# A change to a kernel

A Trainium2 kernel in Tile. Each change is traced through the code before it is run; then its result is given, and at the end why.

## The inputs

From the reference program:

~~~python
D_MODEL = 1024
BATCH = 1
SEQ = 512
DEPTH = 2
HEAD_DIM = 64
ATTN_Q_HEADS = D_MODEL // (2 * HEAD_DIM)
ATTN_KV_HEADS = max(1, ATTN_Q_HEADS // 4)
RET_HEADS = D_MODEL // (2 * HEAD_DIM)
ATTN_WIDTH = ATTN_Q_HEADS * HEAD_DIM
KV_WIDTH = ATTN_KV_HEADS * HEAD_DIM
RET_WIDTH = RET_HEADS * HEAD_DIM
MIX_WIDTH = ATTN_WIDTH + RET_WIDTH
IN_SPLITS = (ATTN_WIDTH,
             ATTN_WIDTH + KV_WIDTH,
             ATTN_WIDTH + 2 * KV_WIDTH,
             ATTN_WIDTH + 2 * KV_WIDTH + RET_WIDTH,
             ATTN_WIDTH + 2 * KV_WIDTH + 2 * RET_WIDTH,
             ATTN_WIDTH + 2 * KV_WIDTH + 3 * RET_WIDTH)
IN_WIDTH = ATTN_WIDTH + 2 * KV_WIDTH + 4 * RET_WIDTH
WINDOW = 128
ATTN_BLOCK = 128
RET_CHUNK = 128
ROPE_THETA = 10000.0
RET_THETA = 10000.0
D_FF = ((8 * D_MODEL // 3 + 127) // 128) * 128
LN_EPS = 1e-5
GN_EPS = 1e-6
DEEPNORM_ALPHA = (2 * DEPTH) ** 0.25
DEEPNORM_BETA = (8 * DEPTH) ** -0.25
_drawn_inputs = setup_inputs
def setup_inputs(seed: int = 0) -> dict:
    key = jax.random.key(seed)
    ks = jax.random.split(key, 16)
    f32 = jnp.float32
    x = jax.random.normal(ks[0], (BATCH, SEQ, D_MODEL), f32)
    col_scale = jnp.concatenate([
        jnp.ones((ATTN_WIDTH + KV_WIDTH,), f32),
        jnp.full((KV_WIDTH,), DEEPNORM_BETA, f32),
        jnp.ones((2 * RET_WIDTH,), f32),
        jnp.full((RET_WIDTH,), DEEPNORM_BETA, f32),
        jnp.ones((RET_WIDTH,), f32)])
    w_in = jax.random.normal(ks[1], (DEPTH, D_MODEL, IN_WIDTH), f32) * (D_MODEL ** -0.5) * col_scale
    w_out = jax.random.normal(ks[2], (DEPTH, MIX_WIDTH, D_MODEL), f32) * (MIX_WIDTH ** -0.5) * DEEPNORM_BETA
    attn_sinks = 0.5 * jax.random.normal(ks[3], (DEPTH, ATTN_Q_HEADS), f32)
    ffn1_w_gu = jax.random.normal(ks[4], (DEPTH, D_MODEL, 2 * D_FF), f32) * (D_MODEL ** -0.5) * DEEPNORM_BETA
    ffn1_w_down = jax.random.normal(ks[5], (DEPTH, D_FF, D_MODEL), f32) * (D_FF ** -0.5) * DEEPNORM_BETA
    ffn2_w_gu = jax.random.normal(ks[6], (DEPTH, D_MODEL, 2 * D_FF), f32) * (D_MODEL ** -0.5) * DEEPNORM_BETA
    ffn2_w_down = jax.random.normal(ks[7], (DEPTH, D_FF, D_MODEL), f32) * (D_FF ** -0.5) * DEEPNORM_BETA
    ln1_g = 1.0 + 0.02 * jax.random.normal(ks[8], (DEPTH, D_MODEL), f32)
    ln1_b = 0.02 * jax.random.normal(ks[9], (DEPTH, D_MODEL), f32)
    ln2_g = 1.0 + 0.02 * jax.random.normal(ks[10], (DEPTH, D_MODEL), f32)
    ln2_b = 0.02 * jax.random.normal(ks[11], (DEPTH, D_MODEL), f32)
    ln3_g = 1.0 + 0.02 * jax.random.normal(ks[12], (DEPTH, D_MODEL), f32)
    ln3_b = 0.02 * jax.random.normal(ks[13], (DEPTH, D_MODEL), f32)
    return {"x": x, "w_in": w_in, "w_out": w_out, "attn_sinks": attn_sinks,
            "ffn1_w_gu": ffn1_w_gu, "ffn1_w_down": ffn1_w_down,
            "ffn2_w_gu": ffn2_w_gu, "ffn2_w_down": ffn2_w_down,
            "ln1_g": ln1_g, "ln1_b": ln1_b, "ln2_g": ln2_g, "ln2_b": ln2_b,
            "ln3_g": ln3_g, "ln3_b": ln3_b}
def setup_inputs(seed=0):
    import zlib
    import numpy as np
    out = dict(_drawn_inputs(seed))
    spreads = {}
    factors = {}
    for name, (base, spread) in spreads.items():
        noise = np.random.default_rng([zlib.crc32(name.encode()), seed]).standard_normal(out[name].shape)
        drawn = base * np.exp(spread * noise) if base else spread * noise
        out[name] = __import__('jax').numpy.asarray(drawn.astype(out[name].dtype))
    for name, factor in factors.items():
        out[name] = (out[name] * factor).astype(out[name].dtype)
    return out
~~~

## The kernel

This version passes the check below.

~~~python
import math
from contextlib import ExitStack
import concourse.bass as bass
from concourse import mybir
from concourse.masks import make_identity
F32 = mybir.dt.float32
F32R = mybir.dt.float32r
AF = mybir.ActivationFunctionType
ALU = mybir.AluOpType
AX = mybir.AxisListType
PSUM = bass.MemoryType.PSUM
DEPTH = 2
SEQ = 512
D = 1024
DFF = 2816
P = 128
KC = D // P
NFP = DFF // 256
NF = DFF // P
NT = SEQ // P
HD = 64
ALPHA = (2 * DEPTH) ** 0.25
LN_EPS = 1e-5
GN_EPS = 1e-6
SCALE = HD ** -0.5
TAIL = 4
UBUFS = 6
LOOK = 6
DELAY = (4, 3, 9, 9)
QA, KA, VA, QR, KR, VR, GR = 0, 512, 640, 768, 1280, 1792, 2304
NOSYNC = mybir.DependencyInfo(mybir.DependencyClass.NoSync, mybir.DependencyReason.DATA)
class Weights:
    def __init__(self, T, items):
        self.T, self.items = T, items
        self.emitted = self.taken = self.out = 0
        self.ready = []
        self.raws, self.nraw = {}, 0
    def pump(self):
        while self.emitted < len(self.items) and self.emitted < self.taken + LOOK:
            raw, load, pool, cut = self.items[self.emitted]
            if pool is None and self.out >= UBUFS:
                return
            self.load(raw, load)
            for r2, l2, _, _ in self.items[self.emitted + 1 :]:
                if r2 != raw:
                    self.load(r2, l2)
                    break
            if pool is None:
                self.out += 1
                hi, lo = self.T.units()
            else:
                hi, lo = pool()
            self.ready.append(cut(self.raws[raw], hi, lo))
            self.emitted += 1
    def load(self, raw, fn):
        if raw not in self.raws:
            self.raws[raw] = fn()
    def get(self):
        self.pump()
        self.taken += 1
        return self.ready.pop(0)
    def done(self, n=1):
        self.out -= n
        self.pump()
class Trunk:
    def __init__(self, tc, ctx):
        self.tc, self.nc = tc, tc.nc
        self.n = 0
        self.now = 0
        self.tasks = []
        nc = self.nc
        self.base = ctx.enter_context(tc.tile_pool(name="base", bufs=1))
        self.rawp = ctx.enter_context(tc.tile_pool(name="rawp", bufs=2))
        self.unit = ctx.enter_context(tc.tile_pool(name="unit", bufs=UBUFS))
        self.small = ctx.enter_context(tc.tile_pool(name="small", bufs=4))
        self.psum = ctx.enter_context(tc.tile_pool(name="psum", bufs=8, space=PSUM))
        self.ident = self.base.tile([P, P], F32, name="ident")
        make_identity(nc, self.ident)
        self.mhalf = self.base.tile([P, 8], F32, name="mhalf")
        nc.vector.memset(self.mhalf, -0.5)
        self.xh = self.base.tile([P, KC, SEQ], F32R, name="xh")
        self.xl = self.base.tile([P, KC, SEQ], F32R, name="xl")
        self.Y = self.base.tile([P, NT, D], F32, name="Y")
    def spawn(self, gen, delay=0):
        task = [self.now + delay, gen]
        self.tasks.append(task)
        return task
    def run(self, task):
        w = next(task[1], None)
        if w is None:
            self.tasks.remove(task)
            return False
        task[0] = self.now + w
        return True
    def step(self):
        self.now += 1
        for task in list(self.tasks):
            while task in self.tasks and task[0] <= self.now:
                self.run(task)
    def finish(self, tasks):
        for task in tasks:
            while task in self.tasks:
                self.run(task)
    def nm(self, s):
        self.n += 1
        return f"{s}_{self.n}"
    def ps(self):
        return self.psum.tile([P, 512], F32, tag="ps", name=self.nm("ps"))
    def raw(self):
        return self.rawp.tile([P, 2048], F32, tag="raw", name=self.nm("raw"))
    def units(self, pool=None, tag="u", bufs=None):
        pool = pool or self.unit
        kw = {} if bufs is None else {"bufs": bufs}
        hi = pool.tile([P, 1024], F32R, tag=tag + "h", name=self.nm("uh"), **kw)
        lo = pool.tile([P, 1024], F32R, tag=tag + "l", name=self.nm("ul"), **kw)
        return hi, lo
    def split(self, hi, lo, src):
        self.nc.scalar.copy(hi, src)
        self.nc.vector.tensor_sub(lo, src, hi.bitcast(F32))
    def mm3(self, out, a, b, start, stop):
        (ah, al), (bh, bl) = a, b
        mm = self.nc.tensor.matmul
        mm(out, ah, bh, start=start, stop=False)
        mm(out, ah, bl, start=False, stop=False)
        mm(out, al, bh, start=False, stop=stop)
    def chain(self, ins, prev):
        if prev is not None:
            self.tc.add_manual_dep(ins.ins, prev.ins.name, NOSYNC, reason="bank order")
        return ins
    def cols_item(self, w, c0, key):
        def load():
            v = self.raw().rearrange("p (k c) -> p k c", k=KC)
            self.nc.sync.dma_start(v, w[:, c0 : c0 + 256].rearrange("(k p) c -> p k c", p=P))
            return v
        def cut(c):
            def go(v, hi, lo):
                hv, lv = (t.rearrange("p (k c) -> p k c", k=KC) for t in (hi, lo))
                self.split(hv, lv, v[:, :, c * P : (c + 1) * P])
                return hv, lv
            return go
        return [(key, load, None, cut(c)) for c in range(2)]
    def pair_item(self, w, c0, key):
        load = self.cols_item(w, c0, key)[0][1]
        def cut(c):
            def go(v, hi, lo):
                r = v[:, :, c * P : (c + 1) * P].rearrange("p k (h i e) -> p k h i e", h=2, e=2)
                h5, l5 = (t.rearrange("p (k h e i) -> p k h e i", k=KC, h=2, e=2) for t in (hi, lo))
                for e in range(2):
                    self.split(h5[:, :, :, e, :], l5[:, :, :, e, :], r[:, :, :, :, e])
                return [t.rearrange("p (k c) -> p k c", k=KC) for t in (hi, lo)]
            return go
        return [(key, load, None, cut(c)) for c in range(2)]
    def heads_item(self, w, cp, key):
        def load():
            v = self.raw().rearrange("p (k v e) -> p k v e", k=KC, v=2)
            for kv in range(2):
                c0 = QA + kv * 256 + cp * P
                self.nc.sync.dma_start(v[:, :, kv, :], w[:, c0 : c0 + P].rearrange("(k p) c -> p k c", p=P))
            return v
        def cut(c):
            def go(v, hi, lo):
                h4, l4 = (t.rearrange("p (k v e) -> p k v e", k=KC, v=2) for t in (hi, lo))
                self.split(h4, l4, v[:, :, :, c * HD : (c + 1) * HD])
                return [t.rearrange("p (k c) -> p k c", k=KC) for t in (hi, lo)]
            return go
        return [(key, load, None, cut(c)) for c in range(2)]
    def wide_item(self, w, c0, kh, key):
        def load():
            v = self.raw().rearrange("p (k c) -> p k c", k=4)
            self.nc.sync.dma_start(v, w[kh * 512 : (kh + 1) * 512, c0 : c0 + 512].rearrange("(k p) c -> p k c", p=P))
            return v
        def cut(j):
            def go(v, hi, lo):
                hv, lv = (t.rearrange("p (k c) -> p k c", k=2) for t in (hi, lo))
                self.split(hv, lv, v[:, 2 * j : 2 * j + 2, :])
                return hv, lv
            return go
        return [(key, load, None, cut(j)) for j in range(2)]
    def rows_item(self, w, r0, key, pools):
        def load():
            v = self.raw().rearrange("p (c n) -> p c n", c=2)
            self.nc.sync.dma_start(v, w[r0 : r0 + 256, :].rearrange("(c p) n -> p c n", p=P))
            return v
        def cut(c):
            def go(v, hi, lo):
                self.split(hi, lo, v[:, c, :])
                return hi, lo
            return go
        return [(key, load, pools[c], cut(c)) for c in range(2)]
    def ffn_items(self, gu, down, key):
        items = []
        for fp in range(NFP):
            a = self.cols_item(gu, fp * 256, (key, "a", fp))
            u = self.cols_item(gu, DFF + fp * 256, (key, "u", fp))
            items += a + u
        for fp in range(NFP):
            late = [self.tail_units if fp * 2 + c >= NF - TAIL else None for c in range(2)]
            items += self.rows_item(down, fp * 256, (key, "d", fp), late)
        return items
    def mix_items(self, w_in, w_out, key):
        items = self.cols_item(w_in, KA, (key, "kv"))
        for cp in range(2):
            items += self.heads_item(w_in, cp, (key, "q", cp))
        for kh in range(2):
            items += self.wide_item(w_in, VR, kh, (key, "vr", kh))
        for pp in range(2):
            k = self.pair_item(w_in, KR + pp * 256, (key, "kr", pp))
            q = self.pair_item(w_in, QR + pp * 256, (key, "qr", pp))
            items += k + q
        for kh in range(2):
            items += self.wide_item(w_in, GR, kh, (key, "gr", kh))
        for j in range(4):
            items += self.rows_item(w_out, j * 256, (key, "o", j), [self.out_units if j < 2 else None] * 2)
        return items
    def proj(self, out, u, t0, t1):
        hv, lv = u
        for k in range(KC):
            self.mm3(out, (hv[:, k, :], lv[:, k, :]),
                     (self.xh[:, k, t0:t1], self.xl[:, k, t0:t1]), k == 0, k == KC - 1)
            if k == KC - 1 or (k == KC // 2 - 1 and t1 - t0 == SEQ):
                yield
    def projs(self, *args):
        for _ in self.proj(*args):
            self.step()
    def proj_tok(self, out, us, t):
        ts = slice(t * P, (t + 1) * P)
        for k in range(KC):
            hv, lv = us[k // 2]
            self.mm3(out, (self.xh[:, k, ts], self.xl[:, k, ts]), (hv[:, k % 2, :], lv[:, k % 2, :]),
                     k == 0, k == KC - 1)
            if k % 4 == 3:
                self.step()
    def to_xT(self, src, t, c0, dst=None):
        nc = self.nc
        xh, xl = dst or (self.xh, self.xl)
        b = self.ps()
        for c in range(4):
            nc.tensor.transpose(b[:, c * P : (c + 1) * P], src[:, c * P : (c + 1) * P], self.ident)
        bv = b.rearrange("p (c t) -> p c t", c=4)
        ts = slice(t * P, (t + 1) * P)
        self.split(xh[:, c0 : c0 + 4, ts], xl[:, c0 : c0 + 4, ts], bv)
    def y_to_xT(self, t):
        self.to_xT(self.Y[:, t, :512], t, 0)
        self.to_xT(self.Y[:, t, 512:], t, 4)
        yield 0
    def load_ln(self, pool, g, b, tag="ln"):
        gb = pool.tile([P, 2, D], F32, tag=tag, name=self.nm("ln"))
        self.nc.sync.dma_start(gb[:, 0, :], g.partition_broadcast(P))
        self.nc.sync.dma_start(gb[:, 1, :], b.partition_broadcast(P))
        return gb[:, 0, :], gb[:, 1, :]
    def norm(self, t, halves, gb, out=None, delay=4):
        nc = self.nc
        g, b = gb
        y = self.Y[:, t, :]
        st = self.small.tile([P, 2, 6], F32, tag="st", name=self.nm("st"))
        for h in range(2):
            hs = slice(h * 512, (h + 1) * 512)
            nc.vector.scalar_tensor_tensor(out=y[:, hs], in0=y[:, hs], scalar=ALPHA, in1=halves[h],
                                           op0=ALU.mult, op1=ALU.add)
            nc.vector.bn_stats(out=st[:, h, :], in_=y[:, hs])
        mv = self.small.tile([P, 2], F32, tag="mv", name=self.nm("mv"))
        nc.vector.bn_aggr(out=mv, in_=st)
        ve = self.small.tile([P, 1], F32, tag="ve", name=self.nm("ve"))
        nc.vector.tensor_scalar_add(ve, mv[:, 1:2], LN_EPS)
        rs = self.small.tile([P, 1], F32, tag="rs", name=self.nm("rs"))
        nc.gpsimd.tensor_tensor(out=rs, in0=ve, in1=self.mhalf[:, 0:1], op=ALU.pow)
        nc.vector.scalar_tensor_tensor(out=y, in0=y, scalar=mv[:, 0:1], in1=g, op0=ALU.subtract, op1=ALU.mult)
        parts = [slice(0, D)] if out is None else [slice(0, 512), slice(512, D)]
        for hs in parts:
            nc.vector.scalar_tensor_tensor(out=y[:, hs], in0=y[:, hs], scalar=rs, in1=b[:, hs],
                                           op0=ALU.mult, op1=ALU.add)
            if out is not None:
                nc.sync.dma_start(out[t * P : (t + 1) * P, hs], y[:, hs])
        if out is None:
            self.pend.append(self.spawn(self.y_to_xT(t), delay))
    def tail_units(self):
        return self.units(self.fpool, "tl", TAIL)
    def ffn(self, g, b, out=None):
        nc, tc, W = self.nc, self.tc, self.W
        with ExitStack() as ctx:
            hpool = ctx.enter_context(tc.tile_pool(name=self.nm("ffnh"), bufs=1))
            pool = ctx.enter_context(tc.tile_pool(name=self.nm("ffn"), bufs=1))
            self.fpool = pool
            hT = hpool.tile([P, NF, SEQ], F32, name=self.nm("hT"))
            def gate(f, a, u, t0, t1):
                sa = pool.tile([P, 512], F32, tag="sa", name=self.nm("sa"), bufs=3)
                nc.scalar.activation(sa[:, : t1 - t0], a[:, : t1 - t0], AF.Silu)
                nc.vector.scalar_tensor_tensor(out=hT[:, f, t0:t1], in0=u[:, : t1 - t0], scalar=0.5,
                                               in1=sa[:, : t1 - t0], op0=ALU.mult, op1=ALU.mult)
            def glu(au, f, t0, t1):
                a, u = self.ps(), self.ps()
                self.projs(a[:, : t1 - t0], au[0], t0, t1)
                self.projs(u[:, : t1 - t0], au[1], t0, t1)
                gate(f, a, u, t0, t1)
            for fp in range(NFP):
                if fp == 0:
                    us = [W.get() for _ in range(6)]
                    au = [(us[0], us[2]), (us[1], us[3])]
                    self.finish(self.pend[:2])
                    more = []
                    for t0 in (0, 256):
                        for c in range(2):
                            glu(au[c], c, t0, t0 + 256)
                            if t0:
                                W.done(2)
                        self.finish(self.pend[2:])
                        self.pend = []
                        more.append(self.ps())
                        self.projs(more[-1][:, :256], us[4], t0, t0 + 256)
                    W.done()
                    continue
                if fp == 1:
                    a1, u0 = us[5], W.get()
                    for i in range(2):
                        t0 = i * 256
                        u = self.ps()
                        self.projs(u[:, :256], u0, t0, t0 + 256)
                        gate(2, more[i], u, t0, t0 + 256)
                    W.done()
                    u1 = W.get()
                    glu((a1, u1), 3, 0, SEQ)
                    W.done(2)
                    continue
                a0, a1, u0 = W.get(), W.get(), W.get()
                glu((a0, u0), fp * 2, 0, SEQ)
                W.done(2)
                u1 = W.get()
                glu((a1, u1), fp * 2 + 1, 0, SEQ)
                W.done(2)
                if fp == NFP // 2:
                    gb = self.load_ln(pool, g, b)
            acc = [[self.ps() for _ in range(2)] for _ in range(NT)]
            def halves():
                for f in range(NF):
                    hh = pool.tile([P, 512], F32R, tag="hh", name=self.nm("hh"), bufs=TAIL)
                    hl = pool.tile([P, 512], F32R, tag="hl", name=self.nm("hl"), bufs=TAIL)
                    self.split(hh, hl, hT[:, f, :])
                    yield hh, hl
            def down(f, u, h, t, q):
                ts = slice(t * P, (t + 1) * P)
                hs = slice(q * 512, (q + 1) * 512)
                self.mm3(acc[t][q], (h[0][:, ts], h[1][:, ts]), (u[0][:, hs], u[1][:, hs]), f == 0, f == NF - 1)
            split = halves()
            ahead = [next(split), next(split)]
            for f in range(NF - TAIL):
                u, h = W.get(), ahead.pop(0)
                ahead.append(next(split))
                for t in range(NT):
                    for q in range(2):
                        down(f, u, h, t, q)
                    if t % 2:
                        self.step()
                W.done()
            ahead += list(split)
            us = [W.get() for _ in range(TAIL)]
            self.pend = []
            for t in range(NT):
                for q in range(2):
                    for i in range(TAIL):
                        down(NF - TAIL + i, us[i], ahead[i], t, q)
                    self.step()
                self.norm(t, acc[t], gb, out, DELAY[t])
    def big(self, shape, dt=F32):
        return self.mpool.tile(shape, dt, tag="t4k", name=self.nm("b"), bufs=8)
    def out_units(self):
        return self.big([P, 1024], F32R), self.big([P, 1024], F32R)
    def tmp(self, tag, bufs):
        return self.cpool.tile([P, 512], F32, tag=tag, name=self.nm(tag), bufs=bufs)
    def mixer(self, sinks, cst, g, b):
        nc, tc, W = self.nc, self.tc, self.W
        with ExitStack() as ctx:
            cp = self.cpool = ctx.enter_context(tc.tile_pool(name=self.nm("mixc"), bufs=1))
            pool = self.mpool = ctx.enter_context(tc.tile_pool(name=self.nm("mix"), bufs=1))
            self.c = {}
            c = self.c
            def const(name, tag=None):
                ap = cst[name]
                c[name] = cp.tile(list(ap.shape), F32, tag=tag or name, name=self.nm(name))
                nc.sync.dma_start(c[name], ap)
            const("ropeC", "cos")
            const("ropeS", "sin")
            for name in ("band", "causal", "diag", "rsc"):
                const(name)
            sk = c["sk"] = cp.tile([P, 8], F32, name=self.nm("sk"))
            nc.sync.dma_start(sk, sinks.partition_broadcast(P))
            c["nsk"] = cp.tile([P, 8], F32, name=self.nm("nsk"))
            nc.vector.tensor_scalar_mul(c["nsk"], sk, -1.0)
            self.kT = self.tmp("qk", 6)
            vaT = self.tmp("pt", 4)
            self.va = cp.tile([P, NT, P], F32, name=self.nm("va"))
            self.qT = [self.big([P, 2, SEQ]) for _ in range(2)]
            self.O = pool.tile([P, NT, 512], F32, name=self.nm("O"))
            yah = pool.tile([P, 4, SEQ], F32R, name=self.nm("yah"))
            yal = pool.tile([P, 4, SEQ], F32R, name=self.nm("yal"))
            self.ya = (yah, yal)
            vr = self.vr = pool.tile([P, NT, 512], F32, tag="vr", name=self.nm("vr"))
            def emit_T(kind, u, t0, t1):
                n = t1 - t0
                b_ = self.ps()
                self.projs(b_[:, :n], u, t0, t1)
                C, S = c["ropeC"][:, t0:t1], c["ropeS"][:, t0:t1]
                if kind == "k":
                    self.rotate(self.kT[:, t0:t1], b_, C, S, n)
                elif kind == "v":
                    nc.scalar.copy(vaT[:, t0:t1], b_[:, :n])
                else:
                    self.rotate(self.qT[kind // 2][:, kind % 2, t0:t1], b_, C, S, n)
            first = [(kind, W.get()) for kind in ("k", "v", 0, 1, 2)]
            self.finish(self.pend[:2])
            for kind, u in first:
                if kind == 2:
                    self.finish(self.pend[2:])
                emit_T(kind, u, 0, 256)
            self.pend = []
            for kind, u in first:
                emit_T(kind, u, 256, SEQ)
                W.done()
            emit_T(3, W.get(), 0, SEQ)
            W.done()
            const("retC", "cos")
            const("retS", "sin")
            b_ = self.ps()
            for n in range(NT):
                nc.tensor.transpose(b_[:, n * P : (n + 1) * P], vaT[:, n * P : (n + 1) * P], self.ident)
            nc.vector.tensor_copy(self.va, b_.rearrange("p (n c) -> p n c", n=NT))
            att, ret = [], []
            us = [W.get() for _ in range(4)]
            for t in range(NT):
                acc = self.ps()
                self.proj_tok(acc, us, t)
                if t == 0:
                    for n in range(NT):
                        rec = {"left": 2}
                        for kv in range(2):
                            att.append(self.spawn(self.attention(n, kv, rec), 2 * (2 * n + kv)))
                nc.scalar.copy(vr[:, t, :], acc)
            W.done(4)
            for pp in range(2):
                kq = [[None, None], [None, None]]
                for i in range(2):
                    for cc in range(2):
                        b_ = self.ps()
                        self.projs(b_, W.get(), 0, SEQ)
                        W.done()
                        dst = self.tmp("qk", 6)
                        self.rotate(dst, b_, c["retC"], c["retS"], SEQ)
                        kq[cc][i] = dst
                        if i:
                            ret.append(self.spawn(self.retention(pp * 2 + cc, kq[cc][1], kq[cc][0]), 2))
            us = [W.get() for _ in range(4)]
            gates = []
            for t in range(NT):
                acc = self.ps()
                self.proj_tok(acc, us, t)
                sg = self.tmp("pt", 4)
                nc.scalar.activation(sg, acc, AF.Silu)
                gates.append(sg)
                if t == 2:
                    self.finish(att)
                    self.finish(ret)
                    gb = self.load_ln(pool, g, b, "vr")
            W.done(4)
            def gated(t):
                nc.vector.tensor_mul(gates[t], gates[t], self.O[:, t, :])
                yield 0
                self.to_xT(gates[t], t, 0)
            gd = [self.spawn(gated(0), 0)]
            self.finish(gd)
            gd = [None] + [self.spawn(gated(t), 4 * (t - 1) + 1) for t in range(1, NT)]
            wo = [W.get() for _ in range(8)]
            self.pend = []
            for t in range(NT):
                acc = [self.ps() for _ in range(2)]
                ts = slice(t * P, (t + 1) * P)
                for j in range(8):
                    if j == 4 and t:
                        self.finish([gd[t]])
                    yh, yl = self.ya if j < 4 else (self.xh, self.xl)
                    cc = j % 4
                    for h in range(2):
                        hs = slice(h * 512, (h + 1) * 512)
                        self.mm3(acc[h], (yh[:, cc, ts], yl[:, cc, ts]), (wo[j][0][:, hs], wo[j][1][:, hs]),
                                 j == 0, j == 7)
                    if j % 2:
                        self.step()
                self.norm(t, acc, gb)
            W.done(4)
    def rotate(self, dst, src, C, S, n):
        nc = self.nc
        sw = self.tmp("sw", 2)
        for q in range(4):
            o = q ^ 1
            nc.scalar.copy(sw[q * 32 : q * 32 + 32, :n], src[o * 32 : o * 32 + 32, :n])
        nc.vector.tensor_mul(dst, src[:, :n], C)
        nc.gpsimd.tensor_mul(sw[:, :n], sw[:, :n], S)
        nc.vector.tensor_add(dst, dst, sw[:, :n])
    def attention(self, n, kv, rec):
        nc = self.nc
        c = self.c
        k0 = max(n - 1, 0) * P
        nk = (n + 1) * P - k0
        nb = nk // P
        ns = slice(n * P, (n + 1) * P)
        pr = slice(kv * HD, (kv + 1) * HD)
        hs = slice(kv * 4, kv * 4 + 4)
        if not rec.get("den"):
            rec["den"] = self.small.tile([P, 8], F32, tag="den", name=self.nm("den"))
        den = rec["den"]
        s = self.big([P, 4, 2 * P])
        for c2 in range(2):
            sb = self.ps().rearrange("p (c k) -> p c k", c=2)
            for cc in range(2):
                nc.tensor.matmul(sb[:, cc, :nk], self.qT[c2][pr, cc, ns], self.kT[pr, k0 : k0 + nk],
                                 start=True, stop=True)
            nc.vector.tensor_tensor(out=s[:, c2 * 2 : c2 * 2 + 2, :nk], in0=sb[:, :, :nk],
                                    in1=c["band"][:, None, 2 * P - nk :].to_broadcast([P, 2, nk]), op=ALU.min)
        m = self.small.tile([P, 4], F32, tag="m", name=self.nm("m"))
        nc.vector.tensor_reduce(out=m, in_=s[:, :, :nk], op=ALU.max, axis=AX.X)
        nc.vector.scalar_tensor_tensor(out=m, in0=m, scalar=-SCALE, in1=c["nsk"][:, hs], op0=ALU.mult, op1=ALU.min)
        es = self.small.tile([P, 4], F32, tag="es", name=self.nm("es"))
        nc.vector.tensor_add(es, m, c["sk"][:, hs])
        for cc in range(4):
            nc.scalar.activation(s[:, cc, :nk], s[:, cc, :nk], AF.Exp, bias=m[:, cc : cc + 1], scale=SCALE,
                                 accum_out=den[:, kv * 4 + cc : kv * 4 + cc + 1])
        nc.scalar.activation(es, es, AF.Exp)
        yield 2
        nc.vector.tensor_add(den[:, hs], den[:, hs], es)
        pT = []
        for kb in range(nb):
            tb = self.ps()
            for cc in range(4):
                nc.tensor.transpose(tb[:, cc * P : (cc + 1) * P], s[:, cc, kb * P : (kb + 1) * P], self.ident)
            pt = self.tmp("pt", 4)
            nc.scalar.copy(pt, tb)
            pT.append(pt)
        yield 1
        if not rec.get("yb"):
            rec["yb"], rec["prev"] = self.ps(), None
        yb = rec["yb"]
        for cc in range(4):
            h = kv * 4 + cc
            for kb in range(nb):
                ins = nc.tensor.matmul(yb[:, h * HD : (h + 1) * HD], pT[kb][:, cc * P : (cc + 1) * P],
                                       self.va[:, n - nb + 1 + kb, pr], start=kb == 0, stop=kb == nb - 1)
                rec["prev"] = self.chain(ins, rec["prev"])
        rec["left"] -= 1
        if rec["left"]:
            return
        rden = self.small.tile([P, 8], F32, tag="rden", name=self.nm("rden"))
        nc.vector.reciprocal(rden, den)
        y = self.tmp("pt", 4)
        nc.vector.tensor_tensor(out=y.rearrange("p (h e) -> p h e", h=8), in0=yb.rearrange("p (h e) -> p h e", h=8),
                                in1=rden[:, :, None].to_broadcast([P, 8, HD]), op=ALU.mult)
        yield 1
        self.to_xT(y, n, 0, self.ya)
    def retention(self, p, qT, kT):
        nc = self.nc
        c, vr, O = self.c, self.vr, self.O
        cj, wk, wq, g128 = (c["rsc"][:, i, :] for i in range(4))
        hp = slice(2 * p, 2 * p + 2)
        ST = []
        for h in range(2):
            pr = slice(h * HD, (h + 1) * HD)
            sb = self.ps()
            for n in range(NT):
                ns = slice(n * P, (n + 1) * P)
                nc.tensor.matmul(sb[:, ns], kT[pr, ns], qT[pr, ns], start=True, stop=True)
            st = self.tmp("rr", 5).rearrange("p (n i) -> p n i", n=NT)
            nc.vector.scalar_tensor_tensor(out=st, in0=sb.rearrange("p (n i) -> p n i", n=NT),
                                           scalar=cj[:, 2 * p + h : 2 * p + h + 1],
                                           in1=c["causal"][:, None, :].to_broadcast([P, NT, P]),
                                           op0=ALU.mult, op1=ALU.mult)
            ST.append(st)
        kb = self.ps()
        for n in range(NT - 1):
            ns = slice(n * P, (n + 1) * P)
            nc.tensor.transpose(kb[:, ns], kT[:, ns], self.ident)
        N3 = (NT - 1) * P
        kw = self.tmp("rr", 5)[:, :N3]
        nc.vector.tensor_tensor(out=kw.rearrange("p (n h e) -> p n h e", n=NT - 1, h=2),
                                in0=kb[:, :N3].rearrange("p (n h e) -> p n h e", n=NT - 1, h=2),
                                in1=wk[:, None, hp, None].to_broadcast([P, NT - 1, 2, HD]), op=ALU.mult)
        yield 1
        kvb = self.ps()
        for n in range(NT - 1):
            ns = slice(n * P, (n + 1) * P)
            nc.tensor.matmul(kvb[:, ns], kw[:, ns], vr[:, n, p * P : (p + 1) * P], start=True, stop=True)
        st = self.tmp("rr", 5)[:, :N3].rearrange("p (n e) -> p n e", n=NT - 1)
        nc.vector.tensor_tensor(out=st, in0=kvb[:, :N3].rearrange("p (n e) -> p n e", n=NT - 1),
                                in1=c["diag"][:, None, :].to_broadcast([P, NT - 1, P]), op=ALU.mult)
        for n in range(1, NT - 1):
            nc.vector.scalar_tensor_tensor(out=st[:, n, :], in0=st[:, n - 1, :], scalar=g128[:, p : p + 1],
                                           in1=st[:, n, :], op0=ALU.mult, op1=ALU.add)
        yield 1
        ob = self.ps()
        prev = None
        for n in range(NT):
            ns = slice(n * P, (n + 1) * P)
            if n:
                ins = nc.tensor.matmul(ob[:, ns], qT[:, ns], st[:, n - 1, :], start=True, stop=False)
                prev = self.chain(ins, prev)
            for h in range(2):
                o0 = n * P + h * HD
                ins = nc.tensor.matmul(ob[:, o0 : o0 + HD], ST[h][:, n, :],
                                       vr[:, n, p * P + h * HD : p * P + (h + 1) * HD],
                                       start=n == 0, stop=n == 0 or h == 1)
                prev = self.chain(ins, prev)
        G = 2 * NT
        oc = self.tmp("rr", 5).rearrange("p (n h e) -> p n h e", n=NT, h=2)
        nc.vector.tensor_tensor(out=oc, in0=ob.rearrange("p (n h e) -> p n h e", n=NT, h=2),
                                in1=wq[:, None, hp, None].to_broadcast([P, NT, 2, HD]), op=ALU.mult)
        ocg = oc.rearrange("p n h e -> p (n h) e")
        mu = self.small.tile([P, G], F32, tag="gmu", name=self.nm("gmu"))
        nc.vector.tensor_reduce(out=mu, in_=ocg, op=ALU.add, axis=AX.X)
        nc.vector.tensor_scalar_mul(mu, mu, 1.0 / HD)
        nc.vector.tensor_tensor(out=ocg, in0=ocg, in1=mu[:, :, None].to_broadcast([P, G, HD]), op=ALU.subtract)
        sq = self.tmp("rr", 5).rearrange("p (g e) -> p g e", g=G)
        nc.scalar.activation(sq, ocg, AF.Square)
        yield 1
        var = self.small.tile([P, G], F32, tag="gvar", name=self.nm("gvar"))
        nc.vector.tensor_reduce(out=var, in_=sq, op=ALU.add, axis=AX.X)
        nc.vector.tensor_scalar(out=var, in0=var, scalar1=1.0 / HD, scalar2=GN_EPS, op0=ALU.mult, op1=ALU.add)
        nc.gpsimd.tensor_tensor(out=var, in0=var, in1=self.mhalf[:, :G], op=ALU.pow)
        nc.vector.tensor_tensor(out=O[:, :, p * P : (p + 1) * P].rearrange("p n (h e) -> p n h e", h=2), in0=oc,
                                in1=var.rearrange("p (n h) -> p n h", n=NT)[:, :, :, None].to_broadcast([P, NT, 2, HD]),
                                op=ALU.mult)
def build(tc, x, w_in, w_out, sinks, f1gu, f1d, f2gu, f2d, l1g, l1b, l2g, l2b, l3g, l3b, cst, out):
    with ExitStack() as ctx:
        T = Trunk(tc, ctx)
        nc = tc.nc
        def load_x(t):
            nc.sync.dma_start(T.Y[:, t, :], x[0, t * P : (t + 1) * P, :])
        load_x(0)
        load_x(1)
        T.pend = [T.spawn(T.y_to_xT(t), DELAY[3]) for t in range(NT)]
        T.finish(T.pend[:2])
        items = []
        for l in range(DEPTH):
            items += T.ffn_items(f1gu[l], f1d[l], (l, 0))
            items += T.mix_items(w_in[l], w_out[l], (l, 1))
            items += T.ffn_items(f2gu[l], f2d[l], (l, 2))
        T.W = Weights(T, items)
        for i in (0, 2):
            T.W.load(items[i][0], items[i][1])
        load_x(2)
        load_x(3)
        for l in range(DEPTH):
            T.ffn(l1g[l], l1b[l])
            T.mixer(sinks[l], cst, l2g[l], l2b[l])
            T.ffn(l3g[l], l3b[l], out[0] if l == DEPTH - 1 else None)
def tables():
    import numpy as np
    f = np.float32
    pos = np.arange(SEQ, dtype=f)
    rope_f = f(10000.0) ** (-np.arange(0, HD, 2, dtype=f) / f(HD))
    ret_f = f(1.0) / (f(10000.0) ** np.linspace(0.0, 1.0, HD // 2, dtype=f))
    t = {}
    for nm, fr in (("rope", rope_f), ("ret", ret_f)):
        ang = (pos[:, None] * fr[None, :]).astype(f)
        c, s = np.cos(ang).T, np.sin(ang).T
        t[nm + "C"] = np.concatenate([c, c, c, c], 0)
        t[nm + "S"] = np.concatenate([-s, s, -s, s], 0)
    i, j = np.arange(P)[:, None], np.arange(P)[None, :]
    big = np.finfo(f).max
    t["band"] = np.concatenate([np.where(j > i, big, -big), np.where(j <= i, big, -big)], 1)
    t["causal"] = (j >= i).astype(f)
    t["diag"] = ((i // HD) == (j // HD)).astype(f)
    lg = np.log1p(-np.exp2(-5.0 - np.arange(8, dtype=np.float64)))
    a = np.arange(P, dtype=np.float64)[:, None]
    r = np.zeros((P, 4, 8))
    r[:, 0] = np.exp(-(a + 1.0) * lg) * SCALE
    r[:, 1] = np.exp((P - 1.0 - a) * lg) * SCALE
    r[:, 2] = np.exp((a + 1.0) * lg)
    g = np.exp(P * lg)
    for p in range(4):
        r[:HD, 3, p], r[HD:, 3, p] = g[2 * p], g[2 * p + 1]
    t["rsc"] = r
    return {n: np.ascontiguousarray(v, dtype=f) for n, v in t.items()}
_INS = ['x', 'w_in', 'w_out', 'attn_sinks', 'ffn1_w_gu', 'ffn1_w_down', 'ffn2_w_gu', 'ffn2_w_down',
        'ln1_g', 'ln1_b', 'ln2_g', 'ln2_b', 'ln3_g', 'ln3_b']
_OUTS = [((1, SEQ, D), 'float32')]
def kernel(**inputs):
    import numpy as _np
    import concourse.bacc as _bacc
    import concourse.tile as _tile
    from concourse import mybir as _mybir
    from concourse.bass_utils import run_bass_kernel_spmd as _run
    nc = _bacc.Bacc("TRN2", target_bir_lowering=False, num_devices=1, dynamic_dma_scratch_size=2048)
    arrays, args, cst = {}, [], {}
    for name in _INS:
        a = _np.ascontiguousarray(inputs[name])
        arrays[f"in_{name}_dram"] = a
        args.append(nc.dram_tensor(f"in_{name}_dram", a.shape, _mybir.dt.from_np(a.dtype), kind="ExternalInput").ap())
    for name, a in tables().items():
        arrays[f"c_{name}_dram"] = a
        cst[name] = nc.dram_tensor(f"c_{name}_dram", a.shape, _mybir.dt.from_np(a.dtype), kind="ExternalInput").ap()
    out = nc.dram_tensor("out_0_dram", _OUTS[0][0], F32, kind="ExternalOutput").ap()
    with _tile.TileContext(nc) as tc:
        build(tc, *args, cst, out)
    r = _run(nc, [arrays], core_ids=[0])
    return r.results[0]["out_0_dram"]
~~~

## The check

Each version is built for the chip and then run in the instruction-level simulator with its race detector on. The run must end, and the outputs must be finite and agree with the reference within bounds. A version can fail by a data race, a semaphore race, a deadlock, NaN or inf, wrong values, a read of memory that it has not written, or a refusal by the build. The simulator fills memory that was never written with NaN and refuses most reads of bytes that still belong to an earlier tile. Tile gives a tile its slot at its first write; tiles of one tag take their slots in the order in which the code first writes them, while other ready work may be reordered; a deadlock over slots is found when the kernel is built. The race detector takes semaphore waits and drains, with what follows from them, as order. Queue order serves between TensorE's matmuls and transposes, except in the row-tile case below; on another engine it does not order a compute instruction's write after an earlier compute instruction's read, whatever the distance. It also counts as data races, when nothing orders them, two engines on one PSUM bank and 32-partition quadrant, reads included; two matmuls from different row tiles of one tiling mode into one bank and quadrant; and two Pool instructions in which different Q7 cores both read or both write the same 16 partitions, the cores being counted from each operand's start partition. A wait on an engine's compute instruction covers its earlier compute instructions. Most reads of SBUF or PSUM bytes last written under another tensor's name are refused, padding included.

## Change 1, to the kernel above

~~~diff
--- before.py
+++ after.py
@@ -176,10 +176,16 @@
                 return hv, lv
             return go
         return [(key, load, None, cut(j)) for j in range(2)]
-    def rows_item(self, w, r0, key, pools):
+    def rows_item(self, w, r0, key, pools, heads=False):
         def load():
             v = self.raw().rearrange("p (c n) -> p c n", c=2)
-            self.nc.sync.dma_start(v, w[r0 : r0 + 256, :].rearrange("(c p) n -> p c n", p=P))
+            if heads:
+                for kv in range(2):
+                    q0 = kv * 256 + r0 // 2
+                    self.nc.sync.dma_start(v[kv * HD : (kv + 1) * HD],
+                                           w[q0 : q0 + P, :].rearrange("(c p) n -> p c n", p=HD))
+            else:
+                self.nc.sync.dma_start(v, w[r0 : r0 + 256, :].rearrange("(c p) n -> p c n", p=P))
             return v
         def cut(c):
             def go(v, hi, lo):
@@ -210,7 +216,7 @@
         for kh in range(2):
             items += self.wide_item(w_in, GR, kh, (key, "gr", kh))
         for j in range(4):
-            items += self.rows_item(w_out, j * 256, (key, "o", j), [self.out_units if j < 2 else None] * 2)
+            items += self.rows_item(w_out, j * 256, (key, "o", j), [self.out_units if j < 2 else None] * 2, j < 2)
         return items
     def proj(self, out, u, t0, t1):
         hv, lv = u
@@ -364,8 +370,8 @@
         return self.mpool.tile(shape, dt, tag="t4k", name=self.nm("b"), bufs=8)
     def out_units(self):
         return self.big([P, 1024], F32R), self.big([P, 1024], F32R)
-    def tmp(self, tag, bufs):
-        return self.cpool.tile([P, 512], F32, tag=tag, name=self.nm(tag), bufs=bufs)
+    def tmp(self, tag, bufs, dt=F32):
+        return self.cpool.tile([P, 512], dt, tag=tag, name=self.nm(tag), bufs=bufs)
     def mixer(self, sinks, cst, g, b):
         nc, tc, W = self.nc, self.tc, self.W
         with ExitStack() as ctx:
@@ -385,10 +391,13 @@
             nc.sync.dma_start(sk, sinks.partition_broadcast(P))
             c["nsk"] = cp.tile([P, 8], F32, name=self.nm("nsk"))
             nc.vector.tensor_scalar_mul(c["nsk"], sk, -1.0)
-            self.kT = self.tmp("qk", 6)
-            vaT = self.tmp("pt", 4)
-            self.va = cp.tile([P, NT, P], F32, name=self.nm("va"))
-            self.qT = [self.big([P, 2, SEQ]) for _ in range(2)]
+            self.kT = [self.tmp("qk", 6, F32R) for _ in range(2)]
+            vaT = self.tmp("rr", 7)
+            va = self.va = [cp.tile([P, 2, NT, P], F32R, name=self.nm("va")) for _ in range(2)]
+            self.qT = [[self.big([P, 2, SEQ], F32R) for _ in range(2)] for _ in range(2)]
+            for v in va:
+                for kv in range(2):
+                    nc.gpsimd.memset(v[:, kv, :, (1 - kv) * HD : (2 - kv) * HD], 0.0)
             self.O = pool.tile([P, NT, 512], F32, name=self.nm("O"))
             yah = pool.tile([P, 4, SEQ], F32R, name=self.nm("yah"))
             yal = pool.tile([P, 4, SEQ], F32R, name=self.nm("yal"))
@@ -399,12 +408,16 @@
                 b_ = self.ps()
                 self.projs(b_[:, :n], u, t0, t1)
                 C, S = c["ropeC"][:, t0:t1], c["ropeS"][:, t0:t1]
+                if kind == "v":
+                    nc.scalar.copy(vaT[:, t0:t1], b_[:, :n])
+                    return
+                r_ = self.tmp("rr", 7)
+                self.rotate(r_[:, :n], b_, C, S, n)
                 if kind == "k":
-                    self.rotate(self.kT[:, t0:t1], b_, C, S, n)
-                elif kind == "v":
-                    nc.scalar.copy(vaT[:, t0:t1], b_[:, :n])
+                    hi, lo = (x[:, t0:t1] for x in self.kT)
                 else:
-                    self.rotate(self.qT[kind // 2][:, kind % 2, t0:t1], b_, C, S, n)
+                    hi, lo = (x[:, kind % 2, t0:t1] for x in self.qT[kind // 2])
+                self.split(hi, lo, r_[:, :n])
             first = [(kind, W.get()) for kind in ("k", "v", 0, 1, 2)]
             self.finish(self.pend[:2])
             for kind, u in first:
@@ -422,7 +435,9 @@
             b_ = self.ps()
             for n in range(NT):
                 nc.tensor.transpose(b_[:, n * P : (n + 1) * P], vaT[:, n * P : (n + 1) * P], self.ident)
-            nc.vector.tensor_copy(self.va, b_.rearrange("p (n c) -> p n c", n=NT))
+            for kv in range(2):
+                cs = slice(kv * HD, (kv + 1) * HD)
+                self.split(va[0][:, kv, :, cs], va[1][:, kv, :, cs], b_.rearrange("p (n c) -> p n c", n=NT)[:, :, cs])
             att, ret = [], []
             us = [W.get() for _ in range(4)]
             for t in range(NT):
@@ -430,7 +445,7 @@
                 self.proj_tok(acc, us, t)
                 if t == 0:
                     for n in range(NT):
-                        rec = {"left": 2}
+                        rec = {}
                         for kv in range(2):
                             att.append(self.spawn(self.attention(n, kv, rec), 2 * (2 * n + kv)))
                 nc.scalar.copy(vr[:, t, :], acc)
@@ -452,7 +467,7 @@
             for t in range(NT):
                 acc = self.ps()
                 self.proj_tok(acc, us, t)
-                sg = self.tmp("pt", 4)
+                sg = self.tmp("rr", 7)
                 nc.scalar.activation(sg, acc, AF.Silu)
                 gates.append(sg)
                 if t == 2:
@@ -503,15 +518,14 @@
         ns = slice(n * P, (n + 1) * P)
         pr = slice(kv * HD, (kv + 1) * HD)
         hs = slice(kv * 4, kv * 4 + 4)
-        if not rec.get("den"):
-            rec["den"] = self.small.tile([P, 8], F32, tag="den", name=self.nm("den"))
-        den = rec["den"]
+        den = self.small.tile([P, 4], F32, tag="den", name=self.nm("den"))
         s = self.big([P, 4, 2 * P])
         for c2 in range(2):
             sb = self.ps().rearrange("p (c k) -> p c k", c=2)
+            q, k = self.qT[c2], self.kT
             for cc in range(2):
-                nc.tensor.matmul(sb[:, cc, :nk], self.qT[c2][pr, cc, ns], self.kT[pr, k0 : k0 + nk],
-                                 start=True, stop=True)
+                self.mm3(sb[:, cc, :nk], (q[0][pr, cc, ns], q[1][pr, cc, ns]),
+                         (k[0][pr, k0 : k0 + nk], k[1][pr, k0 : k0 + nk]), True, True)
             nc.vector.tensor_tensor(out=s[:, c2 * 2 : c2 * 2 + 2, :nk], in0=sb[:, :, :nk],
                                     in1=c["band"][:, None, 2 * P - nk :].to_broadcast([P, 2, nk]), op=ALU.min)
         m = self.small.tile([P, 4], F32, tag="m", name=self.nm("m"))
@@ -521,38 +535,29 @@
         nc.vector.tensor_add(es, m, c["sk"][:, hs])
         for cc in range(4):
             nc.scalar.activation(s[:, cc, :nk], s[:, cc, :nk], AF.Exp, bias=m[:, cc : cc + 1], scale=SCALE,
-                                 accum_out=den[:, kv * 4 + cc : kv * 4 + cc + 1])
+                                 accum_out=den[:, cc : cc + 1])
         nc.scalar.activation(es, es, AF.Exp)
+        nc.vector.tensor_add(den, den, es)
+        nc.vector.reciprocal(den, den)
+        for cc in range(4):
+            nc.scalar.activation(s[:, cc, :nk], s[:, cc, :nk], AF.Copy, scale=den[:, cc : cc + 1])
         yield 2
-        nc.vector.tensor_add(den[:, hs], den[:, hs], es)
-        pT = []
+        pT = [self.big([P, 2, 512], F32R) for _ in range(2)]
         for kb in range(nb):
             tb = self.ps()
             for cc in range(4):
                 nc.tensor.transpose(tb[:, cc * P : (cc + 1) * P], s[:, cc, kb * P : (kb + 1) * P], self.ident)
-            pt = self.tmp("pt", 4)
-            nc.scalar.copy(pt, tb)
-            pT.append(pt)
+            self.split(pT[0][:, kb, :], pT[1][:, kb, :], tb)
         yield 1
-        if not rec.get("yb"):
-            rec["yb"], rec["prev"] = self.ps(), None
+        if kv == 0:
+            rec["yb"] = self.ps()
         yb = rec["yb"]
-        for cc in range(4):
-            h = kv * 4 + cc
-            for kb in range(nb):
-                ins = nc.tensor.matmul(yb[:, h * HD : (h + 1) * HD], pT[kb][:, cc * P : (cc + 1) * P],
-                                       self.va[:, n - nb + 1 + kb, pr], start=kb == 0, stop=kb == nb - 1)
-                rec["prev"] = self.chain(ins, rec["prev"])
-        rec["left"] -= 1
-        if rec["left"]:
-            return
-        rden = self.small.tile([P, 8], F32, tag="rden", name=self.nm("rden"))
-        nc.vector.reciprocal(rden, den)
-        y = self.tmp("pt", 4)
-        nc.vector.tensor_tensor(out=y.rearrange("p (h e) -> p h e", h=8), in0=yb.rearrange("p (h e) -> p h e", h=8),
-                                in1=rden[:, :, None].to_broadcast([P, 8, HD]), op=ALU.mult)
-        yield 1
-        self.to_xT(y, n, 0, self.ya)
+        for kb in range(nb):
+            blk = n - nb + 1 + kb
+            self.mm3(yb, (self.va[0][:, kv, blk, :], self.va[1][:, kv, blk, :]), (pT[0][:, kb, :], pT[1][:, kb, :]),
+                     kv == 0 and kb == 0, kv == 1 and kb == nb - 1)
+        if kv == 1:
+            self.split(self.ya[0][:, :, ns], self.ya[1][:, :, ns], yb.rearrange("p (c q) -> p c q", c=4))
     def retention(self, p, qT, kT):
         nc = self.nc
         c, vr, O = self.c, self.vr, self.O
@@ -565,7 +570,7 @@
             for n in range(NT):
                 ns = slice(n * P, (n + 1) * P)
                 nc.tensor.matmul(sb[:, ns], kT[pr, ns], qT[pr, ns], start=True, stop=True)
-            st = self.tmp("rr", 5).rearrange("p (n i) -> p n i", n=NT)
+            st = self.tmp("rr", 7).rearrange("p (n i) -> p n i", n=NT)
             nc.vector.scalar_tensor_tensor(out=st, in0=sb.rearrange("p (n i) -> p n i", n=NT),
                                            scalar=cj[:, 2 * p + h : 2 * p + h + 1],
                                            in1=c["causal"][:, None, :].to_broadcast([P, NT, P]),
@@ -576,7 +581,7 @@
             ns = slice(n * P, (n + 1) * P)
             nc.tensor.transpose(kb[:, ns], kT[:, ns], self.ident)
         N3 = (NT - 1) * P
-        kw = self.tmp("rr", 5)[:, :N3]
+        kw = self.tmp("rr", 7)[:, :N3]
         nc.vector.tensor_tensor(out=kw.rearrange("p (n h e) -> p n h e", n=NT - 1, h=2),
                                 in0=kb[:, :N3].rearrange("p (n h e) -> p n h e", n=NT - 1, h=2),
                                 in1=wk[:, None, hp, None].to_broadcast([P, NT - 1, 2, HD]), op=ALU.mult)
@@ -585,7 +590,7 @@
         for n in range(NT - 1):
             ns = slice(n * P, (n + 1) * P)
             nc.tensor.matmul(kvb[:, ns], kw[:, ns], vr[:, n, p * P : (p + 1) * P], start=True, stop=True)
-        st = self.tmp("rr", 5)[:, :N3].rearrange("p (n e) -> p n e", n=NT - 1)
+        st = self.tmp("rr", 7)[:, :N3].rearrange("p (n e) -> p n e", n=NT - 1)
         nc.vector.tensor_tensor(out=st, in0=kvb[:, :N3].rearrange("p (n e) -> p n e", n=NT - 1),
                                 in1=c["diag"][:, None, :].to_broadcast([P, NT - 1, P]), op=ALU.mult)
         for n in range(1, NT - 1):
@@ -606,7 +611,7 @@
                                        start=n == 0, stop=n == 0 or h == 1)
                 prev = self.chain(ins, prev)
         G = 2 * NT
-        oc = self.tmp("rr", 5).rearrange("p (n h e) -> p n h e", n=NT, h=2)
+        oc = self.tmp("rr", 7).rearrange("p (n h e) -> p n h e", n=NT, h=2)
         nc.vector.tensor_tensor(out=oc, in0=ob.rearrange("p (n h e) -> p n h e", n=NT, h=2),
                                 in1=wq[:, None, hp, None].to_broadcast([P, NT, 2, HD]), op=ALU.mult)
         ocg = oc.rearrange("p n h e -> p (n h) e")
@@ -614,7 +619,7 @@
         nc.vector.tensor_reduce(out=mu, in_=ocg, op=ALU.add, axis=AX.X)
         nc.vector.tensor_scalar_mul(mu, mu, 1.0 / HD)
         nc.vector.tensor_tensor(out=ocg, in0=ocg, in1=mu[:, :, None].to_broadcast([P, G, HD]), op=ALU.subtract)
-        sq = self.tmp("rr", 5).rearrange("p (g e) -> p g e", g=G)
+        sq = self.tmp("rr", 7).rearrange("p (g e) -> p g e", g=G)
         nc.scalar.activation(sq, ocg, AF.Square)
         yield 1
         var = self.small.tile([P, G], F32, tag="gvar", name=self.nm("gvar"))
@@ -685,7 +690,7 @@
     import concourse.tile as _tile
     from concourse import mybir as _mybir
     from concourse.bass_utils import run_bass_kernel_spmd as _run
-    nc = _bacc.Bacc("TRN2", target_bir_lowering=False, num_devices=1, dynamic_dma_scratch_size=2048)
+    nc = _bacc.Bacc("TRN2", target_bir_lowering=False, num_devices=1, dynamic_dma_scratch_size=1024)
     arrays, args, cst = {}, [], {}
     for name in _INS:
         a = _np.ascontiguousarray(inputs[name])
~~~

### Trace

1. Hunks in order.
 - `rows_item` gains `heads`: the `raw` load becomes two 64-partition DMAs.
 - `mix_items` passes `j < 2`.
 - `tmp` gains a dtype.
 - Mixer setup: `kT` is two F32R `qk` tiles, `vaT` moves to `rr`, `va` is two zero-padded F32R tiles, `qT` is four `t4k` tiles, and Pool memsets are added.
 - `emit_T` rotates into an `rr` tile, then splits.
 - The `va` copy becomes two splits.
 - `rec` loses `left`, and gates move from `pt` to `rr`.
 - `attention`: private `den`, three-term scores, normalisation before the transpose, `t4k` tiles for `pT`, one transposed `yb`, a direct split into `ya`.
 - `rr` goes 5 to 7; DMA scratch goes 2048 to 1024.

2. Do the permuted `w_out` rows meet the new `ya` layout? `yb[kv*64+e, cc*128+q]` holds head `kv*4+cc`, so `ya` chunk c holds heads c and 4+c. For j=1, r0=256 and `q0 = kv*256 + 128`; chunk c, partition p of half kv reads row kv*256+128+c*64+p, which is head kv*4+2+c. That weight is `wo[2+c]`, used with `cc = j % 4` = 2+c. Both DMA sides are [64, 2, 1024], and together they write all of `raw`. The layouts agree.

3. Space in bytes, mixer phase.
 - Base: 512+32+3*16384 = 49696. `rawp` 16384. `unit` 49152. `small`: `st` 256 plus eight tags of 128 = 1280. Subtotal 116512.
 - `cpool`: cos/sin 4096, band 1024, causal and diag 1024, rsc 128, sk and nsk 64, `qk` 12288, `va` 8192, `sw` 4096, `rr` 14336: 45248.
 - `mpool`: `t4k` 32768 plus O, yah, yal, vr at 8192 each: 65536.
 - Sum 227296, with scratch 228320, against 229376 (the Trainium skill's SBUF page gives 224 KiB active per partition). It fits by about 1,000. All DMAs issue from SP, so nothing printed uses the smaller SWDGE scratch.

4. Can `t4k`, 8 slots, deadlock? `qT` holds 4 until the last scores. With spawning at T, the next step is T+1: s0 at T+1, s1 at T+2, pT0 (two tiles) at T+3. That is 4+4 = 8, exactly full. At T+4 task 0 runs its `yb` matmuls, releasing pT0; s0 was released by its transposes; then pT1 and s2 are taken. A middle trip holds pT_i twice plus s_(i+1), three beside `qT`. Task 7 starts at T+14 and ends at T+17.
 The first `out_units` item is index 22, emitted when `taken` is 17, after the third unit of `pp=1`, about T+20. All eight earlier holders have their last readers in the code by then. No cycle.

5. Can `rr`, 7 slots, or `qk`, 6, lock?
 - While rotating, `vaT` holds one slot, and each `r_` dies after its split.
 - The tightest late span, with retention 3 spawned at Y: at Y+2 retention 2 takes oc and sq, retention 3 takes two ST and kw, then gate 0: six. Retention 2's last stage at Y+3 runs before retention 3 takes st. The ends hold at most four gates plus dying tiles.
 - `qk`: two for `kT` and four for `pp=0` make six. `pp=1`'s first rotation comes at T+16, after the attention scores ended and retention 0 passed its k transposes. Slots return in time.

6. `sb` now carries two accumulation groups in one bank: `for cc in range(2)` calls `mm3(..., True, True)` on disjoint columns. The Trainium skill's PSUM page warns that a second `first_mm` clears an open group's bits. Can the build move cc=1's start ahead of cc=0's later terms, since no `chain` joins them? A move would need at least cc=0's operands unready while cc=1's are ready. All of cc=0's q (hi and lo) comes from kind 0 or 2, emitted before kind 1 or 3. `kT` is common to both, and both groups read hi and lo. By the scores, all these were produced before `proj_tok` for t=0, and the three terms of cc=0 become ready no later than cc=1's first. The lower-numbered ready matmul goes first, and the Trainium skill states matmuls start and complete in program order. The operand dates point against a swap.

7. `yb`: `chain` and the `left` count are gone. Each matmul now writes all of `yb`, so overlapping writes order themselves. kv=0, kb=0 has start; every later term adds; kv=1 runs later and stops. For n=0, nb=1 and only `pT[:, 0, :]` is written and read. kv=0 uses `va[:, 0, blk, :]`, values in columns 0:64 and zeros in 64:128; kv=1 mirrors it. The memset slice `(1-kv)*HD : (2-kv)*HD` is 64:128 and then 0:64, for both hi and lo, so every stationary byte is written under its own name.

8. Reads shared by engines. The two `va` splits read one transposed bank from ScalarE and VectorE. ScalarE's second copy could overlap VectorE's first subtraction; Tile orders two engines on one bank of one tensor. The same closes `pT` and `ya`. The memsets all start at partition 0, so each Q7 core keeps its own partitions.

9. Operands. Scores use K=64 at partitions 0 or 64 on both operands, as `pr` selects; different kv use different `sb` tiles, so no bank is shared between row tiles. F32R operands come from ScalarE, VectorE or Pool writes to F32R tiles. An F32R memset on Pool is new; the Trainium skill does not say that it is barred, and zero needs no rounding. `AF.Copy` with a [P,1] scale is within ACTIVATE's stated operands. `va`'s two tiles carry distinct names from `nm`; whether a name separates default tags is the builder's matter.

10. `den`: four accumulator columns fill [P,4], `es` is added, the reciprocal is taken in place, and the four Copies scale exactly `:nk`, the columns transposed next. Masked entries are already zero; the sum is positive, so no division gives inf. Normalising before the V product is equal algebra, and three F32R terms keep near fp32 precision.

11. Weighing: space fits narrowly, slot orders close, and layouts match. The riskiest new access, as judged here, is the pair of unchained groups in `sb`; the earlier `self.split(hi, lo, r_[:, :n])` of the lower kind makes cc=0's operands ready no later than cc=1's. A smaller doubt is the F32R memset. The forecast is that it passes.

Verdict before the run: it passes the check (chance of passing: 79 in 100).

### Result

The version was refused by the build.

~~~text
AssertionError: memset: ap has dtype dt.float32r, which MEMSET cannot write (the compiler back end fails NEFF generation with NCC_IXCG864, an ISA check); memset a float32 bitcast of the access pattern instead, ap.bitcast(dt.float32), which fills it with the constant's float32 bits (a float32r matmul truncates the low 12 mantissa bits of whatever the tile holds)
  line 704, in kernel: build(tc, *args, cst, out)
  line 654, in build: T.mixer(sinks[l], cst, l2g[l], l2b[l])
  line 400, in mixer: nc.gpsimd.memset(v[:, kv, :, (1 - kv) * HD : (2 - kv) * HD], 0.0)
~~~

## Trying a fix

The message says that MEMSET cannot write `dt.float32r`, and its line 400 in `mixer` is `nc.gpsimd.memset(v[:, kv, :, (1 - kv) * HD : (2 - kv) * HD], 0.0)`. Change 1 set this off by allocating both tiles of `va` as F32R and zeroing half of each kv block directly. The loop covers two tiles and two kv blocks, so all four memsets carry the dtype, and the first one built stops the build. Steps 9 and 11 weighed this access and judged it allowed. A repair must write the same zero bytes through an F32 view, while the tiles stay F32R for `split` and `mm3`. A bitcast at the memset does this; an F32 tile would alter the matmul operands. The other printed memset, on `mhalf`, is F32 already.

~~~diff
--- before.py
+++ after.py
@@ -398,5 +398,5 @@
             for v in va:
                 for kv in range(2):
-                    nc.gpsimd.memset(v[:, kv, :, (1 - kv) * HD : (2 - kv) * HD], 0.0)
+                    nc.gpsimd.memset(v[:, kv, :, (1 - kv) * HD : (2 - kv) * HD].bitcast(F32), 0.0)
             self.O = pool.tile([P, NT, 512], F32, name=self.nm("O"))
             yah = pool.tile([P, 4, SEQ], F32R, name=self.nm("yah"))
~~~

The bitcast gives all four memsets a dtype that the message itself names, and `split` already bitcasts sliced F32R views to F32. Zero has the same bits in both dtypes, and no byte of space is added. The build stopped at the first mixer's setup, so later faults may have been hidden: the margin of about 1,000 bytes, the `t4k` slot order and the two unchained groups in `sb`. Those rest on the trace's counts, which favour a pass with real doubt. Chance of passing: 72 in 100.

The patched version passed the check.

The run confirms that the bitcast memset builds and that all of change 1 then passes in the simulator; the patched version was not run on a chip. The patch cures the fault for the check and gives up no overlap and no part of the change. The try's "must" is too strict: by the code's own fills, a copy of F32 zeros into the F32R half, as `split` does with `self.nc.scalar.copy(hi, src)`, is another way to write them. The code shows no other float32r memset to mend.

## Why change 1 failed

An access pattern inherits its tile's dtype unless it is bitcast, and the builder refuses a MEMSET whose pattern has a dtype that the instruction cannot write; the rule comes from the message. Before the change `va` was an F32 tile, filled whole by `nc.vector.tensor_copy`, so no memset touched it. The constant's bits are all zero, so the truncation that the message describes changes nothing.

On a chip. The build refuses this version, so no program exists and nothing reaches a chip.

The trace in hindsight. Step 9 went wrong. It saw the operand and wrote of it: "An F32R memset on Pool is new", then let it pass because "zero needs no rounding". The lack of a bar was taken as permission, and numeric harmlessness was put in place of an operand check. The printed code gave a hint: the one memset in the first kernel's own lines, `nc.vector.memset(self.mhalf, -0.5)`, writes an F32 tile, while its F32R tiles are filled by `split`, that is by a copy and a subtraction. A float32r memset therefore had no precedent there; the exact rule came with the message.

Step 11 named this as "a smaller doubt" and ranked the `sb` groups above it, though a build refusal precedes any run. Step 6 argued against a swap of those groups from operand readiness and the order of matmuls on the engine, joined by "The lower-numbered ready matmul goes first", which no printed line states; the patched version keeps the unchained groups and passes, which bears out the outcome but not that reason. Step 3's sum recounts correctly: 228320 of 229376 leaves about 1,000.

To carry over. When a change makes a tile float32r, check that each instruction that writes it may write that dtype: MEMSET may not, on the whole tile or a part, and takes a float32 bitcast of the pattern instead.
